# A change to a kernel

A Trainium2 kernel in raw Bass. Each change is traced through the code before it is run; then its result is given, and at the end why.

## The inputs

From the reference program:

~~~python
D_MODEL = 1024
BATCH = 1
SEQ = 1024
DEPTH = 2
DEC_BATCH = 8
DEC_SEQ = 8
PAST_LEN = 2048
PAGE_SIZE = 128
N_A_LAYERS = DEPTH // 2
N_B_LAYERS = DEPTH - N_A_LAYERS
A_HEADS = 8
A_DQK = D_MODEL // 16
A_DV = D_MODEL // A_HEADS
A_CHUNK = 64
A_F_BIAS_LO = 3.0
A_F_BIAS_HI = 6.0
B_HEADS = 8
B_D_NOPE = 128
B_D_ROPE = 64
B_D_V = 128
B_KV_RANK = D_MODEL // 4
B_Q_RANK = D_MODEL // 2
Q_BLOCK = 128
ROPE_THETA = 10000.0
ATTN_SCALE = (B_D_NOPE + B_D_ROPE) ** -0.5
N_EXPERTS = 16
N_GROUPS = 4
EXPERTS_PER_GROUP = N_EXPERTS // N_GROUPS
TOP_K = 2
D_EXPERT = D_MODEL // 2
MOE_BLOCK = 128
ALPHA = (2 * DEPTH) ** 0.25
BETA = (8 * DEPTH) ** -0.25
EPS = 1e-6
kernel_name = 'yoco_mlstm_mla_grouped_moe_decoder_step'
f32 = jnp.float32
~~~

The reference program's inputs, by name, type and shape:

~~~text
x_prompt: float32 [1, 1024, 1024]
x_sample: float32 [8, 8, 1024]
cache_latent: float32 [160, 128, 256]
cache_krope: float32 [160, 128, 64]
page_table: int32 [8, 16]
state_C: float32 [1, 8, 8, 64, 128]
state_n: float32 [1, 8, 8, 64]
state_m: float32 [1, 8, 8]
c_prompt: float32 [1, 1024]
c_sample: float32 [8, 1024]
ada_w: float32 [2, 1024, 6144]
ada_b: float32 [2, 6144]
ln_g: float32 [2, 2, 1024]
ln_b: float32 [2, 2, 1024]
a_w_in: float32 [1, 1024, 3088]
a_b_gates: float32 [1, 16]
a_norm_g: float32 [1, 1024]
a_w_out: float32 [1, 1024, 1024]
b_w_kv_a: float32 [1024, 320]
b_kv_norm_g: float32 [256]
b_w_uk: float32 [256, 8, 128]
b_w_uv: float32 [256, 8, 128]
b_w_dq: float32 [1, 1024, 512]
b_q_norm_g: float32 [1, 512]
b_w_uq: float32 [1, 512, 1536]
b_w_o: float32 [1, 1024, 1024]
router_w: float32 [1024, 16]
router_b: float32 [16]
e_w_gate: float32 [2, 16, 1024, 512]
e_w_up: float32 [2, 16, 1024, 512]
e_w_down: float32 [2, 16, 512, 1024]
~~~

## The kernel

This version passes the check below. Parts that the changes do not touch are left out, as marked.

~~~python
from contextlib import ExitStack
import math
import numpy as np
import concourse.bass as bass
from concourse import mybir
F32 = mybir.dt.float32
F32R = mybir.dt.float32r
I32 = mybir.dt.int32
ALU = mybir.AluOpType
ACT = mybir.ActivationFunctionType
AX = mybir.AxisListType.X
P = 128
D = 1024
KD = D // P
# ... lines 15 to 34 left out
E, GROUPS, PER = 16, 4, 4
FE = 512
FT = FE // P
ROWS = P // 2
SLOTS = E + (2 * N - 3 * (ROWS + 1)) // P
PLACES = SLOTS + E + 1
TABLE = SLOTS + 3
# ... lines 42 to 58 left out
def keep_warm(T, g, dst, n):
    for _ in range(n):
        T.matmul(dst, g.ident[:], g.ident[:], start=True, stop=True, skip_group_check=True)
def stage_front(nc, g):
# ... lines 63 to 65 left out
    with nc.cleanup_on_exit(), ExitStack() as ctx:
        def sb(n, s, d=F32):
            return ctx.enter_context(nc.sbuf_tensor(f"in_{n}", s, d))
# ... lines 69 to 77 left out
        raw = sb("w_raw", [P, 2, HALF])
# ... lines 79 to 92 left out
        psG = ctx.enter_context(nc.psum_tensor("in_psG", [P, 2, HALF], F32))
        psA = ctx.enter_context(nc.psum_tensor("in_psA", [P, HALF], F32))
        s_gw, s_gh, s_T, s_xT, s_h, s_hh, s_hl, s_hi, s_lo, s_mm, s_ev, s_gm, s_ge, s_gt, s_gc = (sem(x) for x in (
            "gate_weights_loaded", "gate_upper", "x_turned", "xT_copied", "hT_ready", "hT_upper", "hT_lower", "w_upper",
            "w_lower", "tile_summed", "tile_out", "gates_summed", "gates_out", "gates_turned", "gates_copied"))
# ... lines 98 to 101 left out
        s_raw = [sem("w_loaded0"), sem("w_loaded1")]
# ... lines 103 to 116 left out
        ends = (g.x_at + TILES * D * 4, mods_at + 4 * D * 4)
# ... lines 118 to 142 left out
        GROUPS_AFTER = CHUNKS - 1
# ... lines 144 to 240 left out
        def upper(act, c, i, par):
            act.wait_ge(s_raw[par], 16 * (KD // 2) * (c - 1) + 16 * i + 16)
            nc.scalar.copy(wh[:, c % 2, bass.ds(i * 2 + par, 1), :].rearrange("p o n -> p (o n)"), raw[:, par, :]
                           ).then_inc(s_hi, 1)
        def lower(v, c, i, par):
            v.wait_ge(s_hi, KD * c + i * 2 + par + 1)
            at = (slice(None), c % 2, bass.ds(i * 2 + par, 1), slice(None))
            nc.vector.tensor_tensor(wl[at].rearrange("p o n -> p (o n)"), raw[:, par, :],
                                    wh[at].rearrange("p o n -> p (o n)").bitcast(F32), ALU.subtract).then_inc(s_lo, 1)
# ... lines 250 to 727 left out
def stage_mlstm(nc, g):
    ORDER = (0, PT) + tuple(range(1, PT))
    LAST = len(ORDER) - 1
    S = ORDER.index(PT)
    with nc.cleanup_on_exit(), ExitStack() as ctx:
        def sb(n, s, d=F32):
            return ctx.enter_context(nc.sbuf_tensor(f"m_{n}", s, d))
# ... lines 735 to 784 left out
        s_ng, s_side, s_hi, s_lo, s_mh, s_ml, s_out = (sem(x) for x in (
            "out_norm_loaded", "out_side_loaded", "out_w_upper", "out_w_lower", "mix_upper", "mix_lower", "tile_projected"))
# ... lines 787 to 812 left out
        def _(sp):
# ... lines 814 to 821 left out
            def early(i):
# ... lines 823 to 832 left out
                if not sample:
                    for a in range(2):
                        src = g.interD[t:t + 1, :, :].rearrange("o (c a) s -> o c a s", a=2)[:, :, a, :]
# ... lines 836 to 1023 left out
        def _(po):
# ... lines 1025 to 1060 left out
            def gate(i):
                t, s, _ = at(i)
                po.wait_ge(s_mv, i + 1)
                var, c = mv[:, s, :, 1], inv[:, s, :]
                v, r, w = vr[:], rt[:], nw[:]
                G.tensor_tensor(v, var, c, ALU.mult)
                po.drain()
                G.tensor_tensor(v, v, c, ALU.mult)
                po.drain()
                G.tensor_scalar(v, v, EPS, 3.0e38, ALU.add, ALU.min)
                po.drain()
                G.tensor_tensor(r, v, power[:], ALU.pow)
                po.drain()
                G.tensor_tensor(w, r, v, ALU.mult)
                po.drain()
                G.tensor_tensor(w, w, r, ALU.mult)
                po.drain()
                G.tensor_scalar(w, w, -0.5, 1.5, ALU.mult, ALU.add)
                G.tensor_tensor(r, r, c, ALU.mult)
                po.drain()
                G.tensor_tensor(r, r, w, ALU.mult)
                po.drain()
                po.wait_ge(s_sg[s], loads(i))
                if i >= 1:
                    po.wait_ge(s_y, i)
                G.tensor_tensor(by_head(sga[:]), by_head(sig[:, s, :]), r.unsqueeze(2).broadcast_to([P, H, DV]),
                                ALU.mult).then_inc(s_sga, 1)
# ... lines 1088 to 1105 left out
        def _(act):
# ... lines 1107 to 1115 left out
            def exponentials(i):
# ... lines 1117 to 1122 left out
                for h in range(H):
                    dst = sixteen(ex[:, s, h, :]) if sample else ex[:, s, h, :]
                    src = Mb[:, s, h, 0:NSAMP].rearrange("p (a b) -> p a b", b=16) if sample else Mb[:, s, h, :]
# ... lines 1126 to 1232 left out
        def _(v):
# ... lines 1234 to 1310 left out
            def lower_w(k):
                v.wait_ge(s_hi, k + 1)
                V.scalar_tensor_tensor(out=wl[k], in0=land[k], scalar=ng[:, k:k + 1], in1=wh[k].bitcast(F32),
                                       op0=ALU.mult, op1=ALU.subtract).then_inc(s_lo, 1)
# ... lines 1315 to 1356 left out
def stage_out_proj(nc, g, layer, weight, x_prompt, x_sample):
    with nc.cleanup_on_exit(), ExitStack() as ctx:
        def sb(n, s, d=F32):
            return ctx.enter_context(nc.sbuf_tensor(f"o{layer}_{n}", s, d))
        def sem(n):
            return nc.alloc_semaphore(f"o{layer}_{n}")
# ... lines 1363 to 1370 left out
        raw = sb("w_raw", [P, 2, D])
# ... lines 1372 to 1379 left out
        psR = ctx.enter_context(nc.psum_tensor(f"o{layer}_psR", [P, HALF], F32))
# ... lines 1381 to 1383 left out
        if layer == 0:
            assert nc.sbuf_base <= g.o_z_at
            z, total, nmean, ssq, sd, eps = out_sums(g)
            halves, mix_halves, gate = g.o_w, g.o_mix, g.o_gate
            EARLY = 2
        else:
            halves = [sb(f"w_halves{k}", [P, 2, D], F32R) for k in range(KD)]
            mix_halves, gate = [sb(f"mix_halves{z}", [P, 2, KD, P], F32R) for z in range(2)], sb("gate", [P, D])
# ... lines 1392 to 1394 left out
        READ = 1 if EARLY else 0
# ... lines 1396 to 1399 left out
        s_hi, s_lo, s_ld, s_gate, s_rw, s_mh, s_ml, s_Y, s_read, s_mean, s_sd, s_h2, s_T, s_hT, s_R, s_done = (
# ... lines 1401 to 1411 left out
        FILL = 4
        @block.sync
        def _(sp):
# ... lines 1415 to 1418 left out
            if not EARLY:
                for k in range(KD):
                    if k >= 6:
                        sp.wait_ge(s_lo, k - 5)
# ... lines 1423 to 1425 left out
            if not EARLY:
                sp.dma_start(lg, g.ln_g[2 * layer:2 * layer + 1, :].broadcast_to([P, D])).then_inc(s_ld, 16)
                sp.dma_start(lb, g.ln_b[2 * layer:2 * layer + 1, :].broadcast_to([P, D])).then_inc(s_ld, 16)
# ... lines 1429 to 1438 left out
            if not EARLY:
                sp.wait_ge(s_lo, KD)
            for which, dst in ((GATE1, gateS), (SCALE2, scaleS), (SHIFT2, shiftS)):
                load_mods(sp, g, dst, layer, which, True, s_sample)
            for t in range(TILES):
# ... lines 1444 to 1446 left out
                first = E + FILL * t
                if layer == 0 and first < PLACES:
                    more = min(FILL, PLACES - first) * P
                    sp.dma_start(g.yrows[first * P:first * P + more, :], g.x_prompt[0:more, :]).then_inc(s_fill, 16)
# ... lines 1451 to 1455 left out
        def _(pe):
            T = nc.tensor
            def project(t, ks):
# ... lines 1459 to 1464 left out
                for k in ks:
                    if t == 0:
                        pe.wait_ge(s_lo, k + 1)
                    up, lw = mh[par][:, k, 0:n], ml[par][:, k, 0:n]
# ... lines 1469 to 1525 left out
        def _(act):
            S = nc.scalar
            def upper(t):
                n, par = rows_of(t), t % 2
                if t - 2 >= EARLY:
                    act.wait_ge(s_Y, t - 1 - EARLY)
                S.copy(mh[par][:, :, 0:n], g.mixT[:, :, t * P:t * P + n]).then_inc(s_mh, 1)
# ... lines 1533 to 1555 left out
            def parts_out(t):
                n = rows_of(t)
                act.wait_ge(s_R, t + 1)
                S.copy(parts[:, 0:n], psR[:, 0:n]).then_inc(s_Rc, 1)
            if not EARLY:
                upper(0)
                for k in range(KD):
                    act.wait_ge(s_w[k], 16)
                    S.copy(wh[k], land[k]).then_inc(s_hi, 1)
# ... lines 1565 to 1595 left out
        def _(v):
# ... lines 1597 to 1611 left out
            def lower(t):
                n, par = rows_of(t), t % 2
                v.wait_ge(s_mh, t + 1 - SPLIT)
                V.tensor_tensor(ml[par][:, :, 0:n], g.mixT[:, :, t * P:t * P + n], mh[par][:, :, 0:n].bitcast(F32),
                                ALU.subtract).then_inc(s_ml, 1)
# ... lines 1617 to 1655 left out
            if not EARLY:
                lower(0)
                for k in range(KD):
                    v.wait_ge(s_hi, k + 1)
                    V.tensor_tensor(wl[k], land[k], wh[k].bitcast(F32), ALU.subtract).then_inc(s_lo, 1)
# ... lines 1661 to 1685 left out
def stage_experts(nc, g, layer):
    with nc.cleanup_on_exit(), ExitStack() as ctx:
        def sb(n, s, d=F32):
            return ctx.enter_context(nc.sbuf_tensor(f"e{layer}_{n}", s, d))
        def sem(n):
            return nc.alloc_semaphore(f"e{layer}_{n}")
        UNIT = KD * FE
        PIECES = 4
# ... lines 1694 to 1701 left out
        raw = [raw_gate_up[:, 0, :], raw_gate_up[:, 1, :], raw_down[:]]
# ... lines 1703 to 1707 left out
        xg = sb("xg", [P, D])
        y = sb("y", [P, D])
        parked = g.x[:, PT, :]
        xr = parked[:, 0:KD * ROWS].rearrange("p (k t) -> p k t", k=KD)
        hidr, hr = parked[:, HALF:HALF + FE // 2], parked[:, HALF + FE // 2:D]
        yr = [nc.alloc_sbuf_tensor_at(f"e{layer}_y_rest", [P, FE // 2], F32, offset=g.tri_at), hr]
        psX = ctx.enter_context(nc.psum_tensor(f"e{layer}_psX", [P, KD, P], F32))
        psG = ctx.enter_context(nc.psum_tensor(f"e{layer}_psG", [P, 2, FE], F32))
        psH = ctx.enter_context(nc.psum_tensor(f"e{layer}_psH", [P, FT, P], F32))
        psY = ctx.enter_context(nc.psum_tensor(f"e{layer}_psY", [P, 2, HALF], F32))
        psR = ctx.enter_context(nc.psum_tensor(f"e{layer}_psR", [P, 2, FE // 2], F32))
        s_raw = [sem(f"weights_loaded{z}") for z in range(3)]
        s_hi = [sem(f"upper_parts{z}") for z in range(3)]
        s_lo = [sem(f"lower_parts{z}") for z in range(3)]
        s_used = [sem(f"weights_used{z}") for z in range(3)]
        s_tok, s_ask, s_x, s_xt, s_xh, s_xl, s_xu = (sem(n) for n in (
            "tokens_ready", "rows_asked", "rows_gathered", "rows_turned", "xT_upper", "xT_lower", "xT_half_used"))
        s_silu, s_hid, s_ht, s_hh, s_hl, s_out, s_st, s_end = (sem(n) for n in (
# ... lines 1726 to 1730 left out
        s_rest = [sem(f"raw_weights_used{z}") for z in range(3)]
        s_rx, s_rt, s_rxf, s_rsilu, s_rhid, s_rht, s_rhf, s_rout, s_rst = (sem(f"rest_{n}") for n in (
# ... lines 1733 to 1735 left out
        GATE, UP, DOWN = range(3)
        at = [routing_at]
        def scratch(n, shape, d=F32):
            t = nc.alloc_sbuf_tensor_at(f"e{layer}_{n}", shape, d, offset=at[0])
            at[0] += -(-math.prod(shape[1:]) * 4 // 32) * 32
            return t
# ... lines 1742 to 1748 left out
        mx, ws = scratch("mx", [P, TILES]), scratch("ws", [P, TILES])
        both, place = scratch("both", [P, TILES + 1, E], F32R), scratch("place", sh3)
        before, every = scratch("before", [P, P], F32R), scratch("every", [P, P], F32R)
        more, least = scratch("more", [P, E, TILES]), scratch("least", [P, E, TILES])
        upto, summed = scratch("upto", [P, E, E]), scratch("summed", [P, E, E])
        blocks, ends, tmp = scratch("blocks", [P, E]), scratch("ends", [P, E]), scratch("start", [P, E])
        room, rest, shift = scratch("room", [P, E]), scratch("rest", [P, E]), scratch("shift", [P, E])
        over = scratch("over", sh3)
        destf, desti = scratch("dest_float", [P, 2, TILES]), scratch("dest_whole", [P, 2, TILES], I32)
# ... lines 1758 to 1767 stand in the diff
        def with_rest(eng, count, next_count, work):
            with eng.If(next_count > count):
                work(count)
            with eng.Else():
                eng.sem_inc(s_end, 1)
        def hot_rows(v, k, lo, hi):
            shape = [P, hi - lo, P]
            return v.tensor_tensor(hot_row[:, k, lo:hi, :], counts[:, 0:P].unsqueeze(1).broadcast_to(shape),
                                     partf[:, 1, k * TILES + lo:k * TILES + hi].unsqueeze(2).broadcast_to(shape),
                                     ALU.is_equal)
        def slots(eng, body):
            used = table(eng, g.slots_used, 0)
            with eng.Fori(0, SLOTS - 1) as b:
                with eng.If(used > b + 1):
                    body(b)
                with eng.Else():
                    eng.sem_inc(s_end, 1)
        @block.sync
# ... lines 1786 to 1800 stand in the diff
                fetch(z, layer * E)
                sp.sem_inc(s_rest[z], 1)
            sp.dma_start(g.x_parked, parked[0:NSAMP, :]).then_inc(s_parked, 16)
# ... lines 1804 to 1822 stand in the diff
                for j, src in enumerate((g.ln_g[1:2, :], g.ln_b[1:2, :],
                                         g.mods[0:1, (6 + SCALE1) * D:(7 + SCALE1) * D],
                                         g.mods[0:1, (6 + SHIFT1) * D:(7 + SHIFT1) * D])):
                    sp.dma_start(g.l_rows[j * KD:(j + 1) * KD, :], src.rearrange("o (k p) -> (o k) p", p=P)
# ... lines 1827 to 1832 left out
        def _(po):
# ... lines 1834 to 1842 left out
            def gather_rest(b, h):
                take(h + (SLOTS - 1), 1)
                po.wait_ge(s_xt, b + 1)
                po.sem_inc(s_end, 1)
                nc.gpsimd.indirect_dma_start(xg[0:ROWS, :], None, g.h2, bass.IndirectOffsetOnAxis(tok[0:ROWS, 1:2], axis=0)
                                             ).then_inc(s_rx, 16)
            def slot(b):
                mine, after = rests(po, b + 1, 1)
                po.wait_ge(s_x, 16 * b + 16)
                take(b + 1, 0)
                po.wait_ge(s_xt, b + 1)
                po.sem_inc(s_ask, 1)
                po.wait_ge(s_rt, mine)
                po.sem_inc(s_ask, 1)
                gather(tok[:, 0:1])
                with_rest(po, mine, after, lambda h: gather_rest(b + 1, h))
# ... lines 1859 to 1861 left out
        def _(pe):
# ... lines 1863 to 1878 left out
            def gate(b, half):
                pe.wait_ge(s_xl, b * 2 + half + 1)
                for c in (2 * half, 2 * half + 1):
                    pe.wait_ge(s_lo[GATE], b * PIECES + PIECES + c + 1)
                    mm = piece(psG[:, 0, :], xh, xl, GATE, c, KD // PIECES, rows)
                if half:
                    mm.then_inc(s_used[GATE], 1)
            def up(b):
                pe.wait_ge(s_hid, b + 1)
                for c in range(PIECES):
                    pe.wait_ge(s_lo[UP], b * PIECES + PIECES + c + 1)
                    mm = piece(psG[:, 1, :], xh, xl, UP, c, KD // PIECES, rows)
                    if c == 1:
                        mm.then_inc(s_xu, 1)
                mm.then_inc(s_used[UP], 1)
            def sides(n):
                return [slice(z * n, z * n + n) for z in range(2)]
# ... lines 1896 to 1931 stand in the diff
                    for r, c in zip(sides(ROWS), sides(HALF)):
                        mm = T.matmul(out[r, :], hr[:, at:at + ROWS], raw[DOWN][:, f * D + c.start:f * D + c.stop],
                                      start=(f == 0), stop=(f == FT - 1))
                mm.then_inc(s_rest[DOWN], 1)
            def turn_hidden(b):
                pe.wait_ge(s_hid, b + 2)
# ... lines 1938 to 1971 stand in the diff
            T.matmul(psY[:, 0, 0:(TILES + 1) * E], before[:], b2, start=True, stop=False)
            for s in range(1, TILES + 1):
# ... lines 1974 to 1979 stand in the diff
                for t in range(lo, hi):
                    mm = T.matmul(psH[:, 0, 0:PLACES], hot_row[:, k, t, :], hot_slot[:, k, t, :],
                                  start=(k == 0 and t == 0), stop=(k == 1 and t == TILES - 1))
            mm.then_inc(s_num, 1)
            keep_warm(T, g, psG[:, 1, 0:P], 11)
# ... lines 1985 to 2004 stand in the diff
            def upper(z, b, pieces=range(PIECES)):
# ... lines 2006 to 2014 stand in the diff
                act.wait_ge(s_used[GATE], b + 1)
                S.activation(hid[:], psG[:, 0, :], ACT.Silu).then_inc(s_silu, 1)
# ... lines 2017 to 2019 left out
            def store(b):
                act.wait_ge(s_used[DOWN], b + 2)
# ... lines 2022 to 2024 left out
                act.drain()
                act.sem_inc(s_out, 1)
# ... lines 2027 to 2033 stand in the diff
            def copy_rest_hidden(h):
                act.wait_ge(s_rst, 64 * h)
                act.sem_inc(s_end, 1)
                act.wait_ge(s_rht, h)
                S.copy(hr, psR[:, 1, :]).then_inc(s_rhf, 1)
            def store_rest(h):
                act.wait_ge(s_rest[DOWN], h + 1)
                for j in range(2):
                    S.copy(yr[j][:, :], psR[:, j, :])
                act.drain()
                act.sem_inc(s_rout, 1)
                for z in range(2):
                    for j in range(2):
                        at = z * HALF + j * (HALF // 2)
# ... lines 2048 to 2078 stand in the diff
            S.copy(before[:], g.tri[:, 2, :])
            S.copy(every[:], g.ones[:])
            act.drain()
            act.sem_inc(s_low_tri, 1)
            upper(GATE, 0)
            upper(UP, 0)
# ... lines 2085 to 2097 stand in the diff
                    slot(b)
                with act.Else():
                    act.sem_inc(s_end, 1)
# ... lines 2101 to 2111 stand in the diff
            act.sem_inc(s_end, 1)
        @block.vector
        def _(v):
            V = nc.vector
            def lower(z, b, pieces=range(PIECES)):
                for c in pieces:
                    v.wait_ge(s_hi[z], b * PIECES + PIECES + c + 1)
# ... lines 2119 to 2124 stand in the diff
                V.tensor_tensor(xl[at], psX[at], xh[at].bitcast(F32), ALU.subtract).then_inc(s_xl, 1)
            def multiply(b):
                v.wait_ge(s_silu, b + 1)
                v.wait_ge(s_used[UP], b + 1)
                V.tensor_tensor(hid[:], hid[:], psG[:, 1, :], ALU.mult).then_inc(s_hid, 1)
            def lower_hidden(b):
# ... lines 2131 to 2152 stand in the diff
                down = g.count_down[:, E - n:E].unsqueeze(1).broadcast_to([P, TILES, n])
                V.tensor_reduce(mx[:], values, AX, ALU.max)
                v.drain()
                V.tensor_tensor(hot, values, wide(mx[:], n), ALU.is_equal)
                v.drain()
                V.tensor_tensor(hot, hot, down, ALU.mult)
                v.drain()
                V.tensor_reduce(mx[:], hot, AX, ALU.max)
# ... lines 2161 to 2163 left out
            def tables_of_counts():
                up = g.count_up[:, 0:E]
# ... lines 2166 to 2216 left out
            def count():
# ... lines 2218 to 2259 left out
                V.tensor_tensor(hot_slot[:].rearrange("p k t s -> p (k t) s"),
                                counts[:, 0:PLACES].unsqueeze(1).broadcast_to(by_slot),
                                partf[:, 0, :].unsqueeze(2).broadcast_to(by_slot), ALU.is_equal)
# ... lines 2263 to 2266 left out
                v.sem_inc(s_slot, 1)
                hot_rows(V, 0, 0, TILES).then_inc(s_row, 1)
                hot_rows(V, 1, 0, 5).then_inc(s_row, 1)
# ... lines 2270 to 2289 stand in the diff
            for z in range(3):
                v.sem_inc(s_lo[z], PIECES)
            tables_of_counts()
            choose()
            marked_sums(sc, g.weight[:])
            count()
# ... lines 2296 to 2298 left out
            lower(GATE, 0, range(3))
            lower_x(0, 0)
            lower_x(0, 1)
            lower(GATE, 0, range(3, PIECES))
# ... lines 2303 to 2316 stand in the diff
        def sb(n, s, d=F32):
            return ctx.enter_context(nc.sbuf_tensor(f"c{layer}_{n}", s, d))
        def sem(n):
            return nc.alloc_semaphore(f"c{layer}_{n}")
# ... lines 2321 to 2324 left out
        lg, lbS, gate = sb("lg", [P, D]), sb("lb_sample", [NSAMP, D]), sb("gate", [P, 2, D])
# ... lines 2326 to 2385 left out
        def _(act):
            S = nc.scalar
            def first(t):
# ... lines 2389 to 2406 left out
            for t in range(TILES):
# ... lines 2408 to 2418 left out
                if t < PT:
                    act.wait_ge(s_rec, t + 1)
                    S.activation(diag[:, par, :], g.ident[:], ACT.Copy, scale=sd[:, par:par + 1]).then_inc(s_diag, 1)
# ... lines 2422 to 2488 left out
def stage_combine_latents(nc, g):
# ... lines 2490 to 2492 left out
    with nc.cleanup_on_exit(), ExitStack() as ctx:
        def sb(n, s, d=F32):
            return ctx.enter_context(nc.sbuf_tensor(f"l_{n}", s, d))
        def sem(n):
            return nc.alloc_semaphore(f"l_{n}")
        raw, rows, gate = g.l_raw, g.l_rows, g.l_gate
# ... lines 2499 to 2525 left out
        psK = ctx.enter_context(nc.psum_tensor("l_psK", [P, 2, HALF], F32))
# ... lines 2527 to 2601 left out
        def _(pe):
            T = nc.tensor
            pe.wait_ge(g.s_l_rows, 64)
            T.transpose(psC[:, 0, 0:4 * KD], rows[:], g.ident[0:4 * KD, 0:4 * KD]).then_inc(s_vT, 1)
# ... lines 2606 to 2643 left out
            def turn_latents(i):
# ... lines 2645 to 2653 left out
                T.transpose(psL[:, 2, 0:n], kr[0:n, par, :, :].rearrange("p a r -> p (a r)"),
                            g.ident[0:n, 0:n]).then_inc(s_post, 1)
# ... lines 2656 to 2681 left out
        def _(act):
# ... lines 2683 to 2685 left out
            def upper(k):
                act.wait_ge(s_vec, 1)
                act.wait_ge(g.s_l_raw, 32)
                S.activation(whk[:, k, :], raw[:, k, 0:KVA], ACT.Copy, scale=feat[:, 0, k:k + 1])
                S.activation(whq[:, k, :], raw[:, k, KVA:], ACT.Copy, scale=gain[:, k:k + 1])
                act.drain()
                act.sem_inc(s_up, 1)
            def first(i):
# ... lines 2694 to 2776 left out
        def _(v):
# ... lines 2778 to 2793 left out
            def lower(k):
                v.wait_ge(s_up, k + 1)
                v.wait_ge(s_braw, k + 1)
                V.scalar_tensor_tensor(out=wlk[:, k, :], in0=raw[:, k, 0:KVA], scalar=feat[:, 0, k:k + 1],
                                       in1=whk[:, k, :].bitcast(F32), op0=ALU.mult, op1=ALU.subtract)
                V.scalar_tensor_tensor(out=wlq[:, k, :], in0=raw[:, k, KVA:], scalar=gain[:, k:k + 1],
                                       in1=whq[:, k, :].bitcast(F32), op0=ALU.mult, op1=ALU.subtract)
                v.drain()
                v.sem_inc(s_low, 1)
# ... lines 2803 to 2854 left out
            def normalise(i):
# ... lines 2856 to 2865 left out
                for a in range(2):
                    src = psK[0:n, par, KVR + a * half:KVR + (a + 1) * half].rearrange("p (o c) -> p o c", o=1)
# ... lines 2868 to 2928 left out
def stage_attend(nc, g):
# ... lines 2930 to 2933 left out
    with nc.cleanup_on_exit(), ExitStack() as ctx:
        def sb(n, s, d=F32):
            return ctx.enter_context(nc.sbuf_tensor(f"a_{n}", s, d))
# ... lines 2937 to 3426 left out
        def _(v):
            V = nc.vector
            def lower(pair, par2):
                v.wait_ge(s_wh, pair * 2 + par2 + 1)
                V.tensor_tensor(wnl[:], wn[:], wnh[:].bitcast(F32), ALU.subtract).then_inc(s_wl, 1)
                if not par2:
                    v.wait_ge(s_wrh, pair + 1)
                    V.tensor_tensor(wrl[:], wr[:], wrh[:].bitcast(F32), ALU.subtract).then_inc(s_wrl, 1)
# ... lines 3435 to 3445 left out
            def head(pair, par2, more=True):
                h = pair * 2 + par2
                kind = list(tiles(par2))
                def maximum(t, i, c):
# ... lines 3450 to 3452 left out
                    if i is None:
# ... lines 3454 to 3462 left out
                        else:
                            last = nmS[:, (c - 1) % 2:(c - 1) % 2 + 1]
# ... lines 3465 to 3563 left out
def laid_out(inputs):
# ... lines 3565 to 3589 left out
    o["w_nope"] = uq[..., 0:NOPE].transpose(2, 1, 0, 3).reshape(H, P, 4 * NOPE)
    o["w_rope"] = uq[..., NOPE:NOPE + ROPE].reshape(4, P, H // 2, 2 * ROPE).transpose(2, 1, 0, 3).reshape(H // 2, P, 4 * P)
    uk, uv = a["b_w_uk"], a["b_w_uv"]
    o["w_uk"] = uk.reshape(2, P, H, NOPE).transpose(2, 1, 0, 3).reshape(H, P, 2 * NOPE)
    o["w_ukT"] = uk.transpose(1, 2, 0)
    o["w_uv"] = uv.reshape(2, P, H, DV).transpose(2, 1, 0, 3).reshape(H, P, 2 * DV)
    o["w_o"] = a["b_w_o"][0]
    o["router_w"] = a["router_w"]
# ... lines 3598 to 3604 stand in the diff
    o["cache"] = np.concatenate([lt, np.concatenate([kt, kt], 1), cl], -1)
    o["page_table"] = a["page_table"].reshape(1, BATCHES * PAGES).astype(np.int32)
    return {k: np.ascontiguousarray(v) for k, v in o.items()}
def constants():
# ... lines 3609 to 3611 left out
    o["ident"] = np.eye(P)
    o["tri"] = np.stack([s <= t, (s <= t) & same, s < t], 1)
    row, here = 16 * (s // 32) + s % 32, s % 32 < 16
# ... lines 3615 to 3637 left out
CONST_SHAPES = {k: (v.shape, v.dtype) for k, v in constants().items()}
RESIDENT = ("ident", "tri", "lmask", "qmask", "smask", "zmask", "count_down", "count_up", "steps")
def build(nc, ins, const, outs, stages=99):
# ... lines 3641 to 3681 left out
    with ctx:
        def dram(n, s, d=F32):
            return nc.dram_tensor(n, s, d, kind="Internal").ap()
        def sb(n, s, d=F32):
            return ctx.enter_context(nc.sbuf_tensor(n, s, d))
# ... lines 3687 to 3699 left out
        for k in RESIDENT:
            shape, _ = CONST_SHAPES[k]
# ... lines 3702 to 3704 left out
        g.ident = g.resident["ident"]
# ... lines 3706 to 3711 left out
        g.count_up = g.resident["count_up"]
        g.steps = g.resident["steps"]
        g.logits = sb("logits", [P, TILES, E])
# ... lines 3715 to 3720 stand in the diff
            def gsb(n, s):
                return gated.enter_context(nc.sbuf_tensor(n, s, F32))
            g.gates = gsb("gates", [P, TILES, GATES])
# ... lines 3724 to 3758 left out
        with nc.sbuf_tensor("mixT1", [P, KD, N], F32) as g.mixT:
            with ExitStack() as attending:
                def asb(n, s):
                    return attending.enter_context(nc.sbuf_tensor(n, s, F32))
# ... lines 3763 to 3780 left out
def kernel(**inputs):
# ... lines 3782 to 3787 left out
    table = constants()
# ... lines 3789 to 3806 left out
~~~

## The check

Each version is built for the chip and then run in the instruction-level simulator with its race detector on. The run must end, and the outputs must be finite and agree with the reference within bounds. A version can fail by a data race, a semaphore race, a deadlock, NaN or inf, wrong values, a read of memory that it has not written, or a refusal by the build. The simulator fills memory that was never written with NaN and refuses most reads of bytes that still belong to an earlier tile. The race detector takes semaphore waits and drains, with what follows from them, as order. Queue order serves between TensorE's matmuls and transposes, except in the row-tile case below; on another engine it does not order a compute instruction's write after an earlier compute instruction's read, whatever the distance. It also counts as data races, when nothing orders them, two engines on one PSUM bank and 32-partition quadrant, reads included; two matmuls from different row tiles of one tiling mode into one bank and quadrant; and two Pool instructions in which different Q7 cores both read or both write the same 16 partitions, the cores being counted from each operand's start partition. A wait on an engine's compute instruction covers its earlier compute instructions. Most reads of SBUF or PSUM bytes last written under another tensor's name are refused, padding included.

## Change 1, to the kernel above

~~~diff
--- before.py
+++ after.py
@@ -1758,10 +1758,12 @@
         parti, partf = scratch("part_whole", [P, 2, 2 * TILES], I32), scratch("part_float", [P, 2, 2 * TILES])
         hot_slot, hot_row = scratch("hot_slot", [P, 2, TILES, PLACES], F32R), scratch("hot_row", [P, 2, TILES, P], F32R)
         full = scratch("full", [P, TABLE, E])
-        slotf, restf = scratch("slot_float", [P, TABLE]), scratch("rests", [P, TABLE])
+        full_rest = scratch("full_rest", [P, TABLE, E])
+        slotf, fresh, taken, restf = (scratch(n, [P, TABLE]) for n in ("slot_float", "fresh", "taken", "rests"))
         assert at[0] <= routing_at + 2 * UNIT * 4
         def table(eng, t, at):
-            least, most = (0, E - 1) if t is g.slot_expert else (1, E + 1) if t is g.slot_halves else (E, SLOTS)
+            least, most = ((0, E - 1) if t is g.slot_expert else (0, 1) if t is g.slot_fresh
+                           else (1, E + 1) if t is g.slot_halves else (E, SLOTS))
             return eng.value_load(t[0:1, bass.ds(at, 1)], min_val=least, max_val=most)
         def rests(eng, b, n):
             return [table(eng, g.slot_halves, b + j) for j in range(n + 1)]
@@ -1786,15 +1788,19 @@
         def _(sp):
             def fetch(z, e):
                 src = (g.e_gate, g.e_up, g.e_down)[z]
-                sp.dma_start(raw[z].rearrange("p (k f) -> p k f", k=KD if z < 2 else FT),
-                             src[bass.ds(e, 1)].rearrange("o (k p) f -> p (o k) f", p=P)).then_inc(s_raw[z], 16)
+                sp.dma_start(raw[z], src[bass.ds(e, 1)].rearrange("o p n -> (o p) n")).then_inc(s_raw[z], 16)
             def load(z, b):
-                e = table(sp, g.slot_expert, b) + layer * E
-                count = table(sp, g.slot_halves, b)
-                sp.wait_ge(s_rest[z], count)
-                sp.sem_inc(s_end, 1)
-                sp.wait_ge(s_lo[z], b * PIECES + PIECES)
-                fetch(z, e)
+                with sp.If(table(sp, g.slot_fresh, b) > 0):
+                    e = table(sp, g.slot_expert, b) + layer * E
+                    count = table(sp, g.slot_halves, b)
+                    sp.wait_ge(s_rest[z], count)
+                    sp.sem_inc(s_end, 1)
+                    sp.wait_ge(s_lo[z], b * PIECES + PIECES)
+                    fetch(z, e)
+                with sp.Else():
+                    sp.wait_ge(s_raw[z], b * 16)
+                    sp.sem_inc(s_raw[z], 16)
+                sp.drain()
             sp.dma_start(rb[:], g.router_b.broadcast_to([P, E])).then_inc(s_ld, 16)
             sp.dma_start(counts[:], g.const["counts"]).then_inc(s_ld, 16)
             for z in range(3):
@@ -1804,19 +1810,16 @@
             sp.wait_ge(s_tab, 1)
             load(GATE, 1)
             load(UP, 1)
-            used = table(sp, g.slots_used, 0)
-            with sp.Fori(1, SLOTS - 1) as b:
-                with sp.If(used > b + 1):
-                    load(GATE, b + 1)
-                    load(DOWN, b)
-                    load(UP, b + 1)
-                with sp.Else():
-                    sp.sem_inc(s_end, 1)
-            load(DOWN, used - 1)
+            load(GATE, 2)
+            def slot(b):
+                load(DOWN, b + 1)
+                load(UP, b + 2)
+                load(GATE, b + 3)
+            slots(sp, slot)
             if layer == 0:
                 assert raw_at == g.mix_at and g.l_spare_at <= g.mix_at + 2 * UNIT * 4
                 sp.wait_ge(s_split, 1)
-                count = table(sp, g.slot_halves, used)
+                count = table(sp, g.slot_halves, table(sp, g.slots_used, 0))
                 for z in (GATE, UP):
                     sp.wait_ge(s_rest[z], count)
                     sp.sem_inc(s_end, 1)
@@ -1896,36 +1899,31 @@
             def turn_rest(h):
                 pe.wait_ge(s_rx, 16 * h)
                 pe.sem_inc(s_end, 1)
+                pe.wait_ge(s_rout, h)
+                pe.sem_inc(s_end, 1)
+                xt = psR[:].rearrange("p z (k t) -> p (z k) t", t=ROWS)
                 for k in range(KD):
-                    mm = T.transpose(psX[:, k, 0:ROWS], xg[0:ROWS, k * P:(k + 1) * P], g.ident[0:ROWS, 0:ROWS])
+                    mm = T.transpose(xt[:, k, :], xg[0:ROWS, k * P:(k + 1) * P], g.ident[0:ROWS, 0:ROWS])
                 mm.then_inc(s_rt, 1)
-            def rest_product(z):
+            def rest_product(out, z):
                 for k in range(KD):
                     for r, c in zip(sides(ROWS), sides(FE // 2)):
-                        mm = T.matmul(psR[r, z, :], xr[:, k, :], raw[z][:, k * FE + c.start:k * FE + c.stop],
+                        mm = T.matmul(out[r, :], xr[:, k, :], raw[z][:, k * FE + c.start:k * FE + c.stop],
                                       start=(k == 0), stop=(k == KD - 1))
                 mm.then_inc(s_rest[z], 1)
-            def gate_rest(h, stored):
-                pe.wait_ge(s_rout, stored)
+            def gate_up_rest(h):
+                pe.wait_ge(s_rxf, h)
                 pe.sem_inc(s_end, 1)
-                pe.wait_ge(s_rhf, h)
-                pe.sem_inc(s_end, 1)
-                pe.wait_ge(s_rxf, h)
-                rest_product(GATE)
-            def up_rest(h):
-                pe.wait_ge(s_rsilu, h + 1)
-                pe.sem_inc(s_end, 1)
-                pe.wait_ge(s_rout, h)
-                rest_product(UP)
+                rest_product(psR[:, 0, :], GATE)
+                rest_product(psG[:, 1, 0:FE // 2], UP)
             def turn_rest_hidden(h):
                 pe.wait_ge(s_rhid, h)
                 for j in range(2):
                     mm = T.transpose(psR[:, 1, j * P:(j + 1) * P], hidr[:, j * P:(j + 1) * P], g.ident[:])
                 mm.then_inc(s_rht, 1)
-            def down_rest(h, gates):
-                pe.wait_ge(s_rsilu, gates)
+            def down_rest(h):
+                pe.wait_ge(s_rhf, h)
                 pe.sem_inc(s_end, 1)
-                pe.wait_ge(s_rhf, h + 1)
                 out = psR[:].rearrange("p z f -> p (z f)")
                 for f in range(FT):
                     at = f % 2 * P + f // 2 * ROWS
@@ -1938,34 +1936,32 @@
                 for f in range(FT):
                     mm = T.transpose(psH[:, f, :], hid[:, f * P:(f + 1) * P], g.ident[:])
                 mm.then_inc(s_ht, 1)
-            def down(b, pieces=range(PIECES)):
+            def down(b):
                 pe.wait_ge(s_hl, b + 1)
                 pe.wait_ge(s_out, b + 1)
-                for c in pieces:
+                for c in range(PIECES):
                     pe.wait_ge(s_lo[DOWN], b * PIECES + PIECES + c + 1)
                     for y2 in range(2):
                         mm = piece(psY[:, y2, :], hh, hl, DOWN, c, 1,
                                    lambda k: slice(k * D + y2 * HALF, k * D + (y2 + 1) * HALF))
-                if pieces[-1] == PIECES - 1:
-                    mm.then_inc(s_used[DOWN], 1)
+                mm.then_inc(s_used[DOWN], 1)
             def slot(b):
                 here, soon, later = rests(pe, b, 2)
                 pe.wait_ge(s_xl, b * 2 + 2)
                 turn_x(b + 1)
+                with_rest(pe, here, soon, turn_rest_hidden)
                 up(b)
-                with_rest(pe, here, soon, up_rest)
+                with_rest(pe, here, soon, down_rest)
                 pe.wait_ge(s_silu, b + 1)
                 gate(b + 1, 0)
                 turn_hidden(b)
-                with_rest(pe, here, soon, turn_rest_hidden)
+                with_rest(pe, soon, later, turn_rest)
                 gate(b + 1, 1)
-                with_rest(pe, soon, later, turn_rest)
-                down(b, range(2))
-                with_rest(pe, soon, later, lambda h: gate_rest(h, here))
-                down(b, range(2, PIECES))
-                with_rest(pe, here, soon, lambda h: down_rest(h, later))
+                with_rest(pe, soon, later, gate_up_rest)
+                down(b)
             pe.sem_inc(s_used[DOWN], 1)
             pe.sem_inc(s_rt, 1)
+            keep_warm(T, g, psG[:, 1, 0:P], 36)
             pe.wait_ge(s_oh, 1)
             pe.wait_ge(s_low_tri, 1)
             b2 = both[:].rearrange("p t e -> p (t e)")
@@ -1974,6 +1970,7 @@
                 mm = T.matmul(psY[:, 0, s * E:(TILES + 1) * E], every[:], b2[:, 0:(TILES + 1 - s) * E],
                               start=False, stop=(s == TILES))
             mm.then_inc(s_cnt, 1)
+            keep_warm(T, g, psG[:, 1, 0:P], 26)
             pe.wait_ge(s_slot, 1)
             for j, (k, lo, hi) in enumerate(((0, 0, TILES), (1, 0, 5), (1, 5, TILES))):
                 pe.wait_ge(s_row, j + 1)
@@ -1985,20 +1982,19 @@
             turn_x(0)
             keep_warm(T, g, psG[:, 1, 0:P], 3)
             gate(0, 0)
-            gate(0, 1)
             pe.wait_ge(s_tab, 1)
             first = rests(pe, 0, 1)
             with_rest(pe, *first, turn_rest)
-            with_rest(pe, *first, lambda h: gate_rest(h, h))
+            gate(0, 1)
+            with_rest(pe, *first, gate_up_rest)
             slots(pe, slot)
             last = table(pe, g.slots_used, 0) - 1
-            here, soon, later = rests(pe, last, 2)
+            here, soon = rests(pe, last, 1)
+            with_rest(pe, here, soon, turn_rest_hidden)
             up(last)
-            with_rest(pe, here, soon, up_rest)
+            with_rest(pe, here, soon, down_rest)
             turn_hidden(last)
-            with_rest(pe, here, soon, turn_rest_hidden)
             down(last)
-            with_rest(pe, here, soon, lambda h: down_rest(h, later))
         @block.scalar
         def _(act):
             S = nc.scalar
@@ -2006,9 +2002,13 @@
                 act.wait_ge(s_raw[z], b * 16 + 16)
                 for c in pieces:
                     S.copy(wh[:, z, c * PC:(c + 1) * PC], raw[z][:, c * PC:(c + 1) * PC]).then_inc(s_hi[z], 1)
-            def renew(z, b, used, pieces=range(PIECES)):
-                act.wait_ge(s_used[z], used)
-                upper(z, b, pieces)
+            def renew(z, b, fresh, used, pieces=range(PIECES)):
+                with act.If(fresh > 0):
+                    act.wait_ge(s_used[z], used)
+                    upper(z, b, pieces)
+                with act.Else():
+                    act.drain()
+                    act.sem_inc(s_hi[z], len(pieces))
             def copy_x(half):
                 S.copy(xh[:, half * 4:half * 4 + 4, :], psX[:, half * 4:half * 4 + 4, :]).then_inc(s_xh, 1)
             def silu(b):
@@ -2027,7 +2027,7 @@
                 act.dma_start(g.yrows[bass.ds(b * P, P), :], y[:]).then_inc(s_st, 16)
             def copy_rest(h):
                 act.wait_ge(s_rt, h + 1)
-                S.copy(xr, psX[:, :, 0:ROWS]).then_inc(s_rxf, 1)
+                S.copy(xr, psR[:].rearrange("p z (k t) -> p (z k) t", t=ROWS)).then_inc(s_rxf, 1)
             def silu_rest(h):
                 act.wait_ge(s_rest[GATE], h + 1)
                 S.activation(hidr, psR[:, 0, :], ACT.Silu).then_inc(s_rsilu, 1)
@@ -2048,31 +2048,30 @@
                         act.dma_start(g.yrows[bass.ds((h + (SLOTS - 1)) * P, ROWS), at:at + HALF // 2],
                                       yr[j][z * ROWS:(z + 1) * ROWS, :]).then_inc(s_rst, 16)
             def slot(b, first=False):
+                now, fresh_soon = (table(act, g.slot_fresh, b + j) for j in range(2))
                 here, soon, later = rests(act, b, 2)
-                renew(GATE, b + 1, b + 1)
+                renew(GATE, b + 1, fresh_soon, b + 1)
                 if not first:
                     store(b - 1)
+                with_rest(act, here, soon, copy_rest_hidden)
                 act.wait_ge(s_xt, b + 2)
                 act.wait_ge(s_xu, b + 1)
                 copy_x(0)
-                renew(DOWN, b, b + 1, range(2))
+                renew(DOWN, b, now, b + 1, range(2))
                 act.wait_ge(s_used[UP], b + 1)
                 copy_x(1)
-                renew(DOWN, b, b + 1, range(2, PIECES))
+                renew(DOWN, b, now, b + 1, range(2, PIECES))
+                with_rest(act, here, soon, store_rest)
                 copy_hidden(b)
-                with_rest(act, here, soon, copy_rest_hidden)
-                renew(UP, b + 1, b + 1, range(2))
+                with_rest(act, soon, later, copy_rest)
+                renew(UP, b + 1, fresh_soon, b + 1, range(2))
                 silu(b + 1)
-                with_rest(act, soon, later, copy_rest)
-                renew(UP, b + 1, b + 1, range(2, PIECES))
+                renew(UP, b + 1, fresh_soon, b + 1, range(2, PIECES))
                 with_rest(act, soon, later, silu_rest)
-                with_rest(act, here, soon, store_rest)
             act.sem_inc(s_st, 32)
             act.sem_inc(s_out, 1)
             act.sem_inc(s_rout, 1)
             act.sem_inc(s_rst, 64)
-            act.sem_inc(s_rhf, 1)
-            act.sem_inc(s_rsilu, 1)
             for z in range(3):
                 act.sem_inc(s_hi[z], PIECES)
             S.activation(sc[:], g.logits[:], ACT.Exp, scale=-1.0).then_inc(s_e, 1)
@@ -2085,13 +2084,13 @@
             act.wait_ge(s_xt, 1)
             copy_x(0)
             copy_x(1)
-            silu(0)
             act.wait_ge(s_tab, 1)
-            used = table(act, g.slots_used, 0)
             act.wait_ge(s_parked, 16)
             nearest = rests(act, 0, 1)
             with_rest(act, *nearest, copy_rest)
+            silu(0)
             with_rest(act, *nearest, silu_rest)
+            used = table(act, g.slots_used, 0)
             slot(0, True)
             with act.Fori(1, SLOTS - 1) as b:
                 with act.If(used > b + 1):
@@ -2101,11 +2100,11 @@
             last = used - 1
             here, soon = rests(act, last, 1)
             store(used - 2)
-            renew(DOWN, last, last + 1)
+            with_rest(act, here, soon, copy_rest_hidden)
+            renew(DOWN, last, table(act, g.slot_fresh, last), last + 1)
+            with_rest(act, here, soon, store_rest)
             copy_hidden(last)
-            with_rest(act, here, soon, copy_rest_hidden)
             store(last)
-            with_rest(act, here, soon, store_rest)
             act.wait_ge(s_rst, soon * 64)
             act.sem_inc(s_end, 1)
             act.wait_ge(s_st, used * 16 + 32)
@@ -2119,6 +2118,13 @@
                     at = slice(c * PC, (c + 1) * PC)
                     V.tensor_tensor(wl[:, z, at], raw[z][:, at], wh[:, z, at].bitcast(F32), ALU.subtract
                                     ).then_inc(s_lo[z], 1)
+            def renew(z, b, fresh, pieces=range(PIECES)):
+                with v.If(fresh > 0):
+                    lower(z, b, pieces)
+                with v.Else():
+                    v.drain()
+                    v.wait_ge(s_hi[z], b * PIECES + PIECES + pieces[-1] + 1)
+                    v.sem_inc(s_lo[z], len(pieces))
             def lower_x(b, half):
                 v.wait_ge(s_xh, b * 2 + half + 1)
                 at = (slice(None), slice(half * 4, half * 4 + 4), slice(None))
@@ -2131,22 +2137,23 @@
                 v.wait_ge(s_hh, b + 1)
                 V.tensor_tensor(hl[:], psH[:], hh[:].bitcast(F32), ALU.subtract).then_inc(s_hl, 1)
             def multiply_rest(h):
-                v.wait_ge(s_rsilu, h + 1)
+                v.wait_ge(s_rsilu, h)
                 v.sem_inc(s_end, 1)
                 v.wait_ge(s_rest[UP], h + 1)
-                V.tensor_tensor(hidr, hidr, psR[:, 1, :], ALU.mult).then_inc(s_rhid, 1)
+                V.tensor_tensor(hidr, hidr, psG[:, 1, 0:FE // 2], ALU.mult).then_inc(s_rhid, 1)
             def slot(b):
-                here, soon = rests(v, b, 1)
-                lower(GATE, b + 1)
+                now, fresh_soon = (table(v, g.slot_fresh, b + j) for j in range(2))
+                soon, later = rests(v, b + 1, 1)
+                renew(GATE, b + 1, fresh_soon)
                 lower_x(b + 1, 0)
-                lower(DOWN, b, range(1))
+                renew(DOWN, b, now, range(1))
                 multiply(b)
                 lower_x(b + 1, 1)
-                lower(DOWN, b, range(1, 3))
-                with_rest(v, here, soon, multiply_rest)
+                renew(DOWN, b, now, range(1, 3))
                 lower_hidden(b)
-                lower(DOWN, b, range(3, PIECES))
-                lower(UP, b + 1)
+                renew(DOWN, b, now, range(3, PIECES))
+                renew(UP, b + 1, fresh_soon)
+                with_rest(v, soon, later, multiply_rest)
             def wide(a, n=E):
                 return a.unsqueeze(2).broadcast_to([P, TILES, n])
             def first_largest(values, hot, n):
@@ -2270,20 +2277,25 @@
                 hot_rows(V, 1, 5, TILES).then_inc(s_row, 1)
             def tables():
                 by_table = [P, TABLE, E]
-                V.tensor_tensor(full[:], ends[:].unsqueeze(1).broadcast_to(by_table),
-                                g.count_up[:].unsqueeze(2).broadcast_to(by_table), ALU.is_le)
+                up = g.count_up[:].unsqueeze(2).broadcast_to(by_table)
+                V.tensor_tensor(full[:], ends[:].unsqueeze(1).broadcast_to(by_table), up, ALU.is_le)
+                V.tensor_tensor(full_rest[:], tmp[:].unsqueeze(1).broadcast_to(by_table), up, ALU.is_lt)
+                V.tensor_tensor(taken[:], ends[:, E - 1:E].broadcast_to([P, TABLE]), g.count_up[:], ALU.is_gt)
                 V.tensor_copy(g.slots_used[:], ends[:, E - 1:E])
                 V.tensor_copy(g.dest[:], destf[:])
+                V.memset(fresh[:, 0:1], 1.0)
                 v.drain()
                 V.tensor_reduce(slotf[:], full[:], AX, ALU.add)
-                v.drain()
-                V.tensor_tensor(full[:], full[:], rest[:].unsqueeze(1).broadcast_to(by_table), ALU.mult)
+                V.tensor_tensor(full_rest[:], full_rest[:], rest[:].unsqueeze(1).broadcast_to(by_table), ALU.mult)
+                v.drain()
                 V.tensor_scalar(slotf[:], slotf[:], float(E - 1), None, ALU.min)
-                v.drain()
-                V.tensor_reduce(restf[:], full[:], AX, ALU.add)
+                V.tensor_reduce(restf[:], full_rest[:], AX, ALU.add)
+                v.drain()
                 V.tensor_copy(g.slot_expert[:], slotf[:])
-                v.drain()
                 V.tensor_scalar(g.slot_halves[:], restf[:], 1.0, None, ALU.add)
+                V.tensor_tensor(fresh[:, 1:], slotf[:, 1:], slotf[:, 0:TABLE - 1], ALU.is_gt)
+                v.drain()
+                V.tensor_tensor(g.slot_fresh[:], fresh[:], taken[:], ALU.mult)
                 v.drain()
                 v.sem_inc(s_tab, 1)
             v.sem_inc(s_hid, 1)
@@ -2303,14 +2315,13 @@
             weigh()
             v.drain()
             lower(UP, 0)
+            with_rest(v, *rests(v, 0, 1), multiply_rest)
             slots(v, slot)
             v.drain()
             v.sem_inc(s_split, 1)
             last = table(v, g.slots_used, 0) - 1
-            here, soon = rests(v, last, 1)
-            lower(DOWN, last)
+            renew(DOWN, last, table(v, g.slot_fresh, last))
             multiply(last)
-            with_rest(v, here, soon, multiply_rest)
             lower_hidden(last)
 def stage_combine(nc, g, layer, last):
     with nc.cleanup_on_exit(), ExitStack() as ctx:
@@ -3598,7 +3609,7 @@
     o["router_b"] = a["router_b"].reshape(1, E)
     for n in ("gate", "up", "down"):
         w = a[f"e_w_{n}"]
-        o[f"e_{n}"] = w.reshape((2 * E,) + w.shape[2:])
+        o[f"e_{n}"] = w.reshape(2 * E, -1, P, w.shape[-1]).transpose(0, 2, 1, 3).reshape(2 * E, P, -1)
     cl, ck = a["cache_latent"], a["cache_krope"]
     lt = cl.transpose(0, 2, 1).reshape(-1, 2, P, PAGE).transpose(0, 2, 1, 3).reshape(-1, P, 2 * PAGE)
     kt = ck.transpose(0, 2, 1)
@@ -3715,6 +3726,7 @@
         g.weight = sb("weight", [P, 2, TILES])
         g.dest = sb("dest", [P, 2, TILES], I32)
         g.slot_expert = sb("slot_expert", [P, TABLE], I32)
+        g.slot_fresh = sb("slot_fresh", [P, TABLE], I32)
         g.slot_halves = sb("slot_halves", [P, TABLE], I32)
         g.slots_used = sb("slots_used", [P, 1], I32)
         with ExitStack() as gated:
~~~

### Trace

1. Hunks in order.
- Scratch: adds `full_rest`, `fresh`, `taken`; `table` gains bounds 0..1 for `g.slot_fresh`.
- Sync: `fetch` copies rows of a new DRAM layout. `load` fetches only if `slot_fresh > 0`, otherwise adds 16 to `s_raw[z]`. New order: GATE 1, UP 1, GATE 2, then per slot DOWN b+1, UP b+2, GATE b+3.
- PE: `turn_rest` writes `psR` instead of `psX`. `gate_up_rest` writes `psR[:, 0, :]` and `psG[:, 1, 0:FE // 2]`. `down_rest` waits on `s_rhf`; `slot` is reordered; more `keep_warm`.
- Scalar: `renew` is conditional; `copy_rest` reads `psR`; rest calls move; initial increments of `s_rhf` and `s_rsilu` go.
- Vector: `renew`; `multiply_rest` reads `psG` bank 1; `tables` adds freshness and counts rests by expert start.
- Host: expert weights transposed to `[2E, P, -1]`. Build: `g.slot_fresh`.

2. Does the new layout match `raw`? `reshape(2 * E, -1, P, w).transpose(0, 2, 1, 3)` puts row k*P+p at partition p, block k, as `"o (k p) f -> p (o k) f"` did. The bytes agree.

3. Scratch growth is `full_rest` (TABLE*16*4 bytes) plus two `[P, TABLE]` rows, guarded by the assert on `at[0]`. N is in left-out lines, so the total cannot be formed.

4. Do the `s_raw` counts hold? The first `fetch` brings 16. `load(z, 1)` either fetches or waits for 16 and adds 16, giving 32. A fetch for b first waits for `s_lo[z]` at 4b+4. The Vector engine starts at 4, so this is the conversion of b-1, and that conversion waited for the earlier loads. The Else arm waits for `b * 16`. Each trip adds 16 to a settled value, so no mixed increments can meet a wait.

5. Do `s_hi` and `s_lo` keep step in the Else arms? Scalar drains and adds `len(pieces)`; Vector drains, waits for `b * PIECES + PIECES + pieces[-1] + 1`, and adds the same. For b=1 in one call of four pieces: s_hi 8 to 12, s_lo 8 to 12. Partial calls of 1, 2 and 1 also sum to 4. The old `wh`/`wl` stay valid, and the next fresh arm waits `s_used[z]` at its own count.

6. Tables: `tmp` is the scratch named "start"; its writing is in left-out lines. `fresh[:, 0:1]` and `fresh[:, 1:]` are disjoint; drains separate `slotf`'s clamp from the comparison and the comparison from the multiply. The rest of an expert now counts from the slot after its first one, so it is worked with the first slot, the fresh one.

7. Rest counts: `slot_halves` starts at 1, so the first rest has h=1. Silu raises `s_rsilu` to 1, and `multiply_rest(1)` waits for 1. `s_rhid` becomes 1, `turn_rest_hidden(1)` waits for 1. `s_rhf` becomes 1, `down_rest(1)` waits for 1. The dropped initial increments fit these waits.

8. Does the shared `psR` bank collide? `turn_rest` waits `s_rout` at h, so the previous store has read it. `gate_up_rest` waits `s_rxf` at h, after the copy. `turn_rest_hidden` waits `s_rhid`, which follows silu. `down_rest` waits `s_rhf`. Each handover is closed.

9. And `psG[:, 1, :]`? Before `gate_up_rest`, `turn_hidden(b)` waited `s_hid` at b+2, so `multiply(b)` has read the bank. `up(b + 1)` comes after `turn_rest_hidden`, whose `s_rhid` wait covers `multiply_rest`. The bank is clean, queue order serving between the matmuls.

10. Are `xr`, `hidr` and `hr` safe? `copy_rest` waits `s_rt` at h+1, set by a PE transpose later than the previous rest's matmuls; the Trainium skill's TensorE page says matmuls complete in program order. `silu_rest` follows `s_rest[GATE]` the same way. `copy_rest_hidden` waits `s_rst` at 64*h, covering the stores from `yr[1]`, which is `hr`.

11. What orders the raw weights before `gate_up_rest` reads them? Prologue, slot 0: `raw[GATE]` is covered by `gate(0, 1)` and its `s_lo[GATE]` waits. For `raw[UP]`, Scalar runs `upper(UP, 0)`, which waits `s_raw[UP]` at 16, before `copy_rest`; PE's `s_rxf` wait inherits that. Slot 0 is ordered.

12. Now PE's `slot(0)`, with slot 1 the first slot of expert 1 (fresh) and holding a rest. PE runs `gate(1, 0)`, `turn_hidden(0)`, `turn_rest`, `gate(1, 1)`, then `gate_up_rest`. The last has one wait, `pe.wait_ge(s_rxf, h)`, then `rest_product(psG[:, 1, 0:FE // 2], UP)`, which reads `raw[UP]`. Those bytes come from the DMA of `load(UP, 1)`, complete at `s_raw[UP]` = 32. Has PE inherited a wait for 32?

13. Scalar's `slot(0)` now runs `copy_hidden(0)`, `with_rest(act, soon, later, copy_rest)`, and only then `renew(UP, 1, fresh_soon, 1, range(2))`, whose `upper` waits for 32. So `s_rxf` is raised before that wait, the opposite of the prologue. Vector's `renew(UP, 1)` comes after `lower_hidden(0)`, while PE depends on `multiply(0)` and `lower_x(1, 1)`, both earlier. PE's own `s_lo[UP]` wait for slot 1 is in `up(1)`, in the next slot.

14. Could another load's completion serve? `gate(1, ·)` implies that GATE 1 landed, issued before UP 1. The Trainium skill's DMA page says issue on one queue gives no completion order; only the full semaphore count does. DOWN 0 was fetched earlier still. The Pool gather behind `s_rx` waits on nothing of UP. No path remains.

15. A middle trip, b=5: UP 6 is issued in sync's trip 4, after `s_lo[UP]` shows UP 5 converted; `gate_up_rest` for slot 6 in PE's `slot(5)` again has only `s_rxf`. The last trip is the same. The removed version ran `up_rest` after `up(b)`, whose `s_lo[UP]` waits covered `raw[UP]`; the move dropped that cover.

16. The other rest read, `raw[DOWN]` in `down_rest`, now precedes `down(b)` too. Scalar's `copy_rest_hidden` precedes `renew(DOWN, b)`, so `s_rhf` carries no wait on `s_raw[DOWN]`, and `down(b - 1)` covers only the previous load. For a fresh slot b≥1 this is a second unordered read.

17. Is a deadlock met earlier? GATE 2 waits for `gate_up_rest` of slot 1, which needs DOWN 0 and UP 1, both already issued. `store_rest` waits for `down_rest`, which PE issues before `gate(b + 1, 0)`. No cycle shows.

18. Weighing: the counts, banks and layout hold. The unordered DMA write against PE read of `raw[DOWN]` and `raw[UP]` exists on every schedule in which a fresh slot has a rest, and the rest now sits on each expert's fresh first slot. The forecast is a data race.

Verdict before the run: it fails with a data race (chance of passing: 6 in 100).

### Result

The version failed with a data race.

~~~text
RaceCondition: Single-core race (core 0)
READ(e0_raw_gate_up) without proper synchronization with prior op WRITE(e0_raw_gate_up) that updates e0_weights_loaded1 to 48, but this READ only waited on e0_weights_loaded1 >= 32 since its last clear or decrement (36 increments before that are not counted). The prior op is SDMA packets on HWDGE queue of SP (qSPDynamicHW) engines 0,1,2,3,4,5,6,7,8,9,10,11,12,13,14,15 (#295 on engine 0).
Prior Instruction I-6729 :  SP DMACopy out=[dt.float32@e0_raw_gate_up_set+4096:[[8192, 128], [1, 4096]], R64[SP_bcreg0_lo:SP_bcreg0_hi]] in=[dt.float32@in_e_up_set:R[SP_tmp_6727][[4096, 128], [1, 4096]], R64[SP_bcreg0_lo:SP_bcreg0_hi]] queue=qSPDynamicHW mode=Copy oob_is_err=True cce_op=AluOpType.bypass single_packet=False ant_dge_precooked=True  update:S[e0_weights_loaded1]+=16
Current Instruction I-7416 :  PE Matmult out=[dt.float32@e0_psG_set+512:[[1024, 64], [1, 256]]] in=[dt.float32@e0_raw_gate_up_set+4096:[[8192, 128], [1, 256]], dt.float32@x_set+8192:[[9216, 128], [1, 64]]] start_tensor_calc=True stop_tensor_calc=False tile_size=(128, 64) tile_position=(0, 0) 
~~~

## Trying a fix

Steps 12 to 15 found this. PE's read of `e0_raw_gate_up` at +4096 is `raw[UP]` in `gate_up_rest` for slot 2; its load raises `e0_weights_loaded1` to 48, while PE carries only 32. Step 16's `down_rest` has the same gap. Direct PE waits cover both.

~~~diff
--- before.py
+++ after.py
@@ -1912,6 +1912,8 @@
                                       start=(k == 0), stop=(k == KD - 1))
                 mm.then_inc(s_rest[z], 1)
-            def gate_up_rest(h):
+            def gate_up_rest(h, b):
                 pe.wait_ge(s_rxf, h)
+                pe.sem_inc(s_end, 1)
+                pe.wait_ge(s_raw[UP], b * 16 + 16)
                 pe.sem_inc(s_end, 1)
                 rest_product(psR[:, 0, :], GATE)
@@ -1922,6 +1924,8 @@
                     mm = T.transpose(psR[:, 1, j * P:(j + 1) * P], hidr[:, j * P:(j + 1) * P], g.ident[:])
                 mm.then_inc(s_rht, 1)
-            def down_rest(h):
+            def down_rest(h, b):
                 pe.wait_ge(s_rhf, h)
+                pe.sem_inc(s_end, 1)
+                pe.wait_ge(s_raw[DOWN], b * 16 + 16)
                 pe.sem_inc(s_end, 1)
                 out = psR[:].rearrange("p z f -> p (z f)")
@@ -1952,5 +1956,5 @@
                 with_rest(pe, here, soon, turn_rest_hidden)
                 up(b)
-                with_rest(pe, here, soon, down_rest)
+                with_rest(pe, here, soon, lambda h: down_rest(h, b))
                 pe.wait_ge(s_silu, b + 1)
                 gate(b + 1, 0)
@@ -1958,5 +1962,5 @@
                 with_rest(pe, soon, later, turn_rest)
                 gate(b + 1, 1)
-                with_rest(pe, soon, later, gate_up_rest)
+                with_rest(pe, soon, later, lambda h: gate_up_rest(h, b + 1))
                 down(b)
             pe.sem_inc(s_used[DOWN], 1)
@@ -1987,5 +1991,5 @@
             with_rest(pe, *first, turn_rest)
             gate(0, 1)
-            with_rest(pe, *first, gate_up_rest)
+            with_rest(pe, *first, lambda h: gate_up_rest(h, 0))
             slots(pe, slot)
             last = table(pe, g.slots_used, 0) - 1
@@ -1993,5 +1997,5 @@
             with_rest(pe, here, soon, turn_rest_hidden)
             up(last)
-            with_rest(pe, here, soon, down_rest)
+            with_rest(pe, here, soon, lambda h: down_rest(h, last))
             turn_hidden(last)
             down(last)
~~~

Each rest now waits for the full count of the load it reads. Later increments of `s_raw[z]` follow the counted ones, through `s_lo[z]` in the fetching arm and the `b * 16` wait in the other. UP b+1 and DOWN b are issued before anything that needs the waiting rest, so no deadlock is expected. A second fault in the reordered rests or the unseen lines is the main risk; a pass is likelier than not. Chance of passing: 77 in 100.

The patched version passed the check.

The run confirms that both rest reads are ordered, and no second fault shows; the patched version was not run on a chip. It is a cure: the matmuls wait for the transfers they read. The DOWN wait was not tested alone. Because the UP wait stands before `rest_product(psR[:, 0, :], GATE)`, the GATE product gives up its overlap with the UP transfer. `raw[GATE]` needs no mend: `gate` waits on `s_lo[GATE]` first.

## Why change 1 failed

The rule is that a reader of a DMA's bytes must be ordered after the load's completion, as a wait, its own or inherited, for that load's full semaphore count orders it. The Trainium skill's DMA page gives it: only the full count means that all data landed. By that page a chip could multiply stale weights too. Before the change, `up_rest` ran after `up(b)` and `down_rest` after `down(b, range(2, PIECES))`, whose `s_lo` waits covered these bytes.

The trace in hindsight. The forecast was right. Steps 12 to 14 decided it. They took slot 1; the run stopped at slot 2, the middle-trip case of step 15, with the same missing wait.

Step 18 is too wide: "exists on every schedule in which a fresh slot has a rest", said of both buffers. By step 11, `raw[UP]` is ordered for slot 0.

The failing run settles the UP read. Step 16's `raw[DOWN]` read is not in the message; the patched version gives it a wait too, and no run shows whether it would have been reported by itself. Steps 3, 6, 7 and 14 rest partly on left-out lines: the space total, the write of `tmp`, some starting counts, and `take`.

To carry over. When a product that reads a DMA buffer directly is moved ahead of the work whose waits covered that load, follow each remaining wait back to its increment and check that it includes the load's full semaphore count for that slot.
